# A change to a kernel

A Trainium2 kernel in Tile. Each change is traced through the code before it is run; then its result is given, and at the end why.

## The inputs

From the reference program:

~~~python
D_MODEL = 1024
BATCH = 1
SEQ = 512
DEPTH = 1
HEAD_DIM = 64
D_ATTN = D_MODEL // 2
D_RWKV = D_MODEL - D_ATTN
N_Q_HEADS = D_ATTN // HEAD_DIM
N_KV_HEADS = max(1, N_Q_HEADS // 4)
Q_PER_KV = N_Q_HEADS // N_KV_HEADS
D_KV = N_KV_HEADS * HEAD_DIM
WINDOW = 128
BLOCK = 128
N_BUCKETS = 32
MAX_DISTANCE = 128
N_RWKV_HEADS = D_RWKV // HEAD_DIM
LORA_DECAY = 64
LORA_ICLR = 64
LORA_GATE = 128
RWKV_COLS = 3 * D_RWKV + LORA_DECAY + LORA_ICLR + LORA_GATE
RWKV_SPLITS = (D_RWKV, 2 * D_RWKV, 3 * D_RWKV, 3 * D_RWKV + LORA_DECAY, 3 * D_RWKV + LORA_DECAY + LORA_ICLR)
D_IN = D_ATTN + 2 * D_KV + RWKV_COLS
D_FF = 4 * D_MODEL
CONV_WIDTH = 3
NORM_EPS = 1e-6
GN_EPS = 64e-5
NEG_INF = -1e30
DEPTH_2 = 2
ROT_DIM = HEAD_DIM // 4
ROPE_THETA = 500000.0
Q_BLOCK = 128
EPS = 1e-6
FOX_HEADS = D_MODEL // (2 * HEAD_DIM)
FOX_WIDTH = FOX_HEADS * HEAD_DIM
FOX_FGATE_BIAS = 3.0
DIFF_V_DIM = 2 * HEAD_DIM
DIFF_HEADS = D_MODEL // (2 * DIFF_V_DIM)
DSA_NOPE = HEAD_DIM - ROT_DIM
def setup_inputs(seed=0):
    out = dict(first_inputs(seed))
    for name, value in second_inputs(seed + 1).items():
        if name != "x":
            out[name + "_2"] = value
    return out
def setup_inputs(seed=0):
    import zlib
    import numpy as np
    out = dict(_drawn_inputs(seed))
    spreads = {}
    factors = {'norm_mix_post': 2.691,
     'norm_ffn_pre': 2.943,
     'norm_ffn_post': 3.988,
     'sinks': 4.297,
     'ln_x_g': 3.039,
     'attn_norm_2': 3.798,
     'ffn_norm_2': 4.288,
     'final_norm_2': 2.848,
     'ev_fgate_b_2': 5.496,
     'ev_lambda_q1_2': 3.653,
     'ev_lambda_k1_2': 2.684,
     'ev_subln_2': 7.25,
     'od_kv_norm_2': 8.0,
     'ffn_conv_b_2': 4.213}
    for name, (base, spread) in spreads.items():
        noise = np.random.default_rng([zlib.crc32(name.encode()), seed]).standard_normal(out[name].shape)
        drawn = base * np.exp(spread * noise) if base else spread * noise
        out[name] = __import__('jax').numpy.asarray(drawn.astype(out[name].dtype))
    for name, factor in factors.items():
        out[name] = (out[name] * factor).astype(out[name].dtype)
    return out
~~~

## The kernel

This version passes the check below. Parts that the changes do not touch are left out, as marked.

~~~python
import math
from contextlib import ExitStack, contextmanager
import numpy as np
import concourse.bass as bass
import concourse.tile as tile
from concourse import mybir
from concourse._compat import with_exitstack
F32 = mybir.dt.float32
F32R = mybir.dt.float32r
BF16 = mybir.dt.bfloat16
I32 = mybir.dt.int32
AF = mybir.ActivationFunctionType
OP = mybir.AluOpType
AX = mybir.AxisListType
PSUM = bass.MemoryType.PSUM
DRAM = bass.MemoryType.DRAM
CFG = {'order': 'D0 PK A0 D1 Q0 Q1 I0 A1 I1 J0 B0 Q2 S0 Q3 D2 A2 J1 I2 S1 B1 S2 J2 D3 s0 S3 A3 I3 r1 J3 s2 s1 B2 s3 B3 r0 r2 r3 F', 'inv': 'VVVV', 'rt': 'G', 'bt': 'G', 'bh': 'G', 'kh': 'G', 'kk': 'V', 't1': 'V', 'th': 'G', 'at': 'A', 'ti': 'A', 'sh': 'V', 'bb': 'bbbs', 'ob': 'onno', 'fa': 2, 'oa': 2, 'yc': [1, 1], 'xc': [1, 1], 'xa': ['GVGGGGVV', 'GVGGVGGV'], 'ev': 0, 'mb': 'qqb', 'fb': 'qqb', 'rc': 1, 'xm': [('ld', 'cs', 'th', 'dec')], 'xf': [('z', 'z', 'z', 'z')], 'mp': 'on', 'fp': 'os', 'rkv': 5, 'wo0': 0, 'wo1': 0, 'up': 0, 'wi': 0, 'spare': '', 'ahead': 'bno|a', 'hpi': 200, 'uact': 'A'}
P = 128
S = 512
D = 1024
NB = 4
# ... lines 22 to 34 left out
M2 = {"ot": 7, "cT": 4, "aq": 3, "ak": 3, "avt": 3, "p": 4, "pT": 3, "PT": 4, "on": 2, "pre": 2}
M3 = {"ot": 4, "pre": 2, "rtmp": 1, "isc": 3, "irl": 1, "selb": 3, "kf": 4, "vd": 4, "PT": 3,
      "sq": 2, "sk": 2, "svt": 2, "e": 3, "sg": 2, "cq": 4, "w3": 3}
# ... lines 38 to 41 left out
def _pv_layout():
    at = 0
    for name, n in (("n_mix_pre", 8), ("n_mix_post", 8), ("n_ffn_pre", 8), ("n_ffn_post", 8), ("shift", 14),
                    ("w0", 4), ("a0", 4), ("k_k", 4), ("k_a", 4), ("r_k", 4), ("ln_g", 4), ("ln_b", 4),
# ... lines 46 to 51 left out
class K:
# ... lines 53 to 68 left out
    def slot(self, name, shape=(P, S), dt=F32, tag=None):
        self.n += 1
        tag = tag or name
        if tag in GLOBAL:
            return self.xp.tile(list(shape), dt, name=f"{name}_{self.n}", tag=tag, bufs=GLOBAL[tag])
        return self.t.tile(list(shape), dt, name=f"{name}_{self.n}", tag=tag, bufs=self.bufs.get(tag, 1))
    def small(self, name, n, dt=F32):
        self.n += 1
        return self.t.tile([P, n], dt, name=f"{name}_{self.n}", tag="s_" + name, bufs=self.bufs.get("s_" + name, 2))
# ... lines 78 to 95 left out
    def pstr(self, tag="tr"):
        if tag == "tr":
            self.nt += 1
            tag = "n" if self.held else "na"[self.nt % 2]
        return self.bank(tag)
# ... lines 101 to 113 left out
    def split(self, x, name):
        nc = self.nc
        hi, lo = self.slot(name + "h", dt=F32R), self.slot(name + "l", dt=F32R)
        nc.scalar.activation(hi, x, AF.Copy)
        nc.vector.tensor_tensor(lo, x, hi.bitcast(F32), op=OP.subtract)
        return hi, lo
    def rsqrt(self, v, n):
        nc = self.nc
        i, y, h, t = self.small("ri", n, I32), self.small("ry", n), self.small("rh", n), self.small("rt", n)
        nc.vector.tensor_scalar(i, v.bitcast(I32), 1, None, op0=OP.logical_shift_right)
        nc.vector.tensor_scalar(y.bitcast(I32), i, -1, 0x5F3759DF, op0=OP.mult, op1=OP.add)
        nc.vector.tensor_scalar(h, v, -0.5, None, op0=OP.mult)
        for _ in range(3):
            nc.vector.tensor_tensor(t, y, y, op=OP.mult)
            nc.vector.tensor_tensor(t, t, h, op=OP.mult)
            nc.vector.scalar_tensor_tensor(y, t, 1.5, y, op0=OP.add, op1=OP.mult)
        return y
    def bcast_rows(self, y, ptag="tr"):
        q = self.pstr(ptag)
        for b in range(y.shape[1]):
            self.nc.tensor.transpose(q[:, b * P:(b + 1) * P], y[:, b:b + 1].to_broadcast([P, P]), self.ident)
        return q
    def squares(self, xs, chains=1, tag=None):
# ... lines 137 to 139 left out
        for m, x in enumerate(xs):
            sq = self.slot("nsq", tag=tag)[:, :w]
            nc.scalar.activation(sq, x, AF.Square)
            if m < chains or m == len(xs) - 1:
                heads.append(sq)
            else:
                acc = heads[m % chains]
                (nc.gpsimd if m % chains == 0 else nc.vector).tensor_tensor(acc, acc, sq, op=OP.add)
        return heads
    def sums(self, ss, b0, heads):
        for b in range(heads[0].shape[1] // P):
            for i, sq in enumerate(heads):
                self.nc.tensor.matmul(ss[:, b0 + b:b0 + b + 1], sq[:, b * P:(b + 1) * P], self.ones[:, 0:1],
                                      start=(i == 0), stop=(i == len(heads) - 1))
    def inv_norm(self, ss, nb, n, eps, ptag="tr"):
        v = self.small("v", nb)
        self.nc.vector.tensor_scalar(v, ss[:, :nb], 1.0 / n, eps, op0=OP.mult, op1=OP.add)
        return self.bcast_rows(self.rsqrt(v, nb), ptag)
    def inv_rms(self, xs, eps, ptag="tr", chains=1, spare=None):
        ss = self.pstr(ptag)
# ... lines 160 to 164 left out
    def scale(self, x, t, gm, cols=(0, S)):
# ... lines 166 to 168 left out
        nc.scalar.activation(hi, x[:, c0:c1], AF.Identity, scale=gm)
        nc.vector.scalar_tensor_tensor(lo, x[:, c0:c1], gm, hi.bitcast(F32), op0=OP.mult, op1=OP.subtract)
    def scaled(self, xs, g):
        out = self.scaled_tiles()
        for m, x in enumerate(xs):
            self.scale(x, out[m], self.pv[:, g + m:g + m + 1])
# ... lines 175 to 177 left out
    def keep(self, q):
        bc = self.slot("bc")
        self.nc.scalar.activation(bc, q, AF.Copy)
# ... lines 181 to 208 left out
    def to_rows(self, x, name, ptag="tr"):
        nc = self.nc
        q = self.pstr(ptag)
        for b in range(NB):
            nc.tensor.transpose(q[:, b * P:(b + 1) * P], x[:, b * P:(b + 1) * P], self.ident)
        o = self.slot(name)
        nc.scalar.activation(o, q, AF.Copy)
        return o
    def ffn(self, x, h, up, down, cw, nf, chunks, act, done, bc=None, parts=((0, S),), mid=None, before=None, after=None):
# ... lines 218 to 222 left out
        for ci, (f0, f1) in enumerate(chunks):
# ... lines 224 to 226 left out
            for f in range(f0, f1):
                z = []
                for part in range(2):
# ... lines 230 to 235 left out
                    nc.scalar.activation(y, v, AF.Identity, bias=col(3), scale=col(2))
# ... lines 237 to 257 left out
            for m in range(8):
                q = self.psq()
                self.dense(q, down, g)
                if ci == 0:
                    acc[m] = self.slot("acc")
                    nc.scalar.activation(acc[m], q, AF.Copy)
# ... lines 264 to 338 left out
class Stream:
# ... lines 340 to 358 left out
    def unit(self, tags=None):
# ... lines 360 to 369 left out
        for i, (a, b) in enumerate(zip(hi, lo)):
            part = raw[:, i * n:(i + 1) * n]
            nc.scalar.activation(a, part, AF.Copy)
            (nc.gpsimd if self.pool > 0 else nc.vector).tensor_tensor(b, part, a.bitcast(F32), op=OP.subtract)
# ... lines 374 to 378 left out
def post_add(k, x, y, g, eps, cols, h, g2, i):
    nc = k.nc
    bc = k.inv_rms(y, eps, chains=CFG["yc"][i])
    def apply():
        for m in range(8):
            yc, xc = y[m], x[m][:, cols[0]:cols[1]]
            nc.vector.scalar_tensor_tensor(yc, yc, k.pv[:, g + m:g + m + 1], bc, op0=OP.mult, op1=OP.mult)
            (nc.vector if CFG["xa"][i][m] == "V" else nc.gpsimd).tensor_tensor(xc, xc, yc, op=OP.add)
            k.scale(x[m], h[m], k.pv[:, g2 + m:g2 + m + 1], cols)
    return apply
def boundary(k, x, h, st, applies, banks, tags, post, more=None):
# ... lines 390 to 392 left out
    for i, cols in enumerate(HALVES):
# ... lines 394 to 398 left out
        heads.append(k.squares([t[:, c0:c1] for t in x], CFG["xc"][i], tags[i]))
    st.ready += qs
    ss = k.pstr()
# ... lines 402 to 406 left out
M1 = {"u": 2, "rkv": 5, "bon": 2, "aab": 2, "vt": 2, "bht": 2, "kht": 2, "ar": 2, "RT": 1, "rq": 2, "rwo": 2,
# ... lines 408 to 445 left out
def gate_weights(k, I):
# ... lines 447 to 451 left out
    nc.scalar.activation(wz[:, :, 0:8], wf, AF.Copy)
    nc.vector.tensor_tensor(wz[:, :, 8:16], wf, wz[:, :, 0:8].bitcast(F32), op=OP.subtract)
# ... lines 454 to 466 left out
def first_mixer(k, I):
    nc = k.nc
    pv = k.pv
    C = 64
    def pcol(name, i):
        return pv[:, PV[name] + i:PV[name] + i + 1]
    om = k.small("om", 14)
    nc.vector.tensor_scalar(om, pv[:, PV["shift"]:PV["shift"] + 14], -1.0, 1.0, op0=OP.mult, op1=OP.add)
    hw0 = k.small("hw0", 4)
    nc.vector.tensor_scalar(hw0, pv[:, PV["w0"]:PV["w0"] + 4], 0.5, None, op0=OP.mult)
    ha0 = k.small("ha0", 4)
    nc.vector.tensor_scalar(ha0, pv[:, PV["a0"]:PV["a0"] + 4], 0.5, None, op0=OP.mult)
    hka = k.small("hka", 8)
# ... lines 480 to 494 left out
    blk1 = k.slot("blk1", (P, P + 2))
    nc.sync.dma_start(blk1, I["c_blk"])
    reset = k.slot("reset")
    nc.gpsimd.memset(reset, 1.0)
    nc.gpsimd.memset(reset.rearrange("p (c t) -> p c t", t=C)[:, :, 0:1], 0.0)
    tinit = k.slot("tinit", (P, 8, 32))
    nc.sync.dma_start(tinit, I["c_tinit"])
    msk = k.slot("msk", (P, 2, C))
# ... lines 503 to 510 left out
    def swa_table():
        oh, rb = k.slot("sws"), k.small("rb", 8)
        nc.gpsimd.dma_start(oh[:32, :384], I["c_onehot"])
        nc.gpsimd.dma_start(rb[:32], I["rel_bias"])
        q = k.pstr("a")
# ... lines 516 to 524 left out
        sk = k.small("sink", 8)
        nc.gpsimd.dma_start(sk, I["sinks"].partition_broadcast(P))
        nsk = k.small("nsink", 8)
        nc.vector.tensor_scalar(nsk, sk, -1.0, None, op0=OP.mult)
        SW.update(sink=sk, nsink=nsk, J=J, scr=scr)
    def shifted(i, name):
# ... lines 531 to 534 left out
        nc.scalar.activation(y, u, AF.Identity, scale=om[:, i:i + 1])
        nc.vector.scalar_tensor_tensor(y[:, 1:], u[:, :S - 1], pcol("shift", i), y[:, 1:], op0=OP.mult, op1=OP.add)
# ... lines 537 to 541 left out
    nc.scalar.activation(sg, sg, AF.Tanh, scale=0.5)
# ... lines 543 to 546 left out
    def chunks(t):
        return t.rearrange("p (c t) -> p c t", t=C)
# ... lines 549 to 551 left out
    def stage_a(j):
        r, kt, v = DP[j]
        q = k.pss()
        nc.tensor.matmul(q, lora[0:64, j * P:(j + 1) * P], z[0:64], start=True, stop=True)
        ld = k.slot("ld")
        nc.scalar.activation(ld, q, AF.Tanh, bias=hw0[:, j:j + 1], scale=0.5)
        nc.vector.tensor_scalar(ld, ld, -0.5 * KAPPA, -0.5 * KAPPA, op0=OP.mult, op1=OP.add)
        cs = k.slot("cs")
        nc.vector.tensor_tensor_scan(cs, reset, ld, 0.0, op0=OP.mult, op1=OP.add)
        q = k.pss()
        nc.tensor.matmul(q, lora[64:128, j * P:(j + 1) * P], z[64:128], start=True, stop=True)
        th = k.slot("th")
        nc.scalar.activation(th, q, AF.Tanh, bias=ha0[:, j:j + 1], scale=0.5)
        dec, inv = k.slot("dec"), ld
        nc.scalar.activation(dec, cs, AF.Exp)
        nc.scalar.activation(inv, cs, AF.Exp, scale=-1.0)
        kk, sq = k.slot("kk"), k.slot("ksq")
        (nc.scalar.activation(kk, kt, AF.Copy, scale=pcol("k_k", j)) if CFG["kk"] == "A" else E("kk").tensor_scalar(kk, kt, pcol("k_k", j), None, op0=OP.mult))
        nc.scalar.activation(sq, kk, AF.Square)
        n2 = k.pss()
        for b in range(NB):
            nc.tensor.matmul(n2[:, 2 * b:2 * b + 2], sq[:, b * P:(b + 1) * P], blk1[:, P:P + 2], start=True, stop=True)
        nv = k.small("nv", 8)
        nc.vector.tensor_scalar(nv, n2[:, :8], 1e-24, None, op0=OP.max)
        y = k.rsqrt(nv, 8)
        wide = k.slot("kti", (P, 8, 64))
        nc.vector.tensor_copy(wide, y[:, :, None].to_broadcast([P, 8, 64]))
        bc = k.pss()
        for b in range(NB):
            nc.tensor.transpose(bc[:, b * P:(b + 1) * P], wide[:, 2 * b:2 * b + 2].rearrange("p a b -> p (a b)"), k.ident)
        nc.vector.tensor_tensor(kk, kk, bc, op=OP.mult)
        kk3, dec3 = chunks(kk), chunks(dec)
        ar = k.slot("ar", (P, 8, 2, C))
        at3, rt = ar[:, :, 0], ar[:, :, 1]
        nc.vector.scalar_tensor_tensor(at3[:, :, 1:], kk3[:, :, 1:], -1.0, dec3[:, :, :C - 1], op0=OP.mult, op1=OP.mult)
        nc.vector.tensor_scalar(at3[:, :, 0:1], kk3[:, :, 0:1], -1.0, None, op0=OP.mult)
        E("rt").tensor_tensor(rt, chunks(r), dec3, op=OP.mult)
        t1 = k.slot("t1")
        (nc.scalar.activation(t1, th, AF.Identity, scale=hka[:, j:j + 1], bias=hka[:, 4 + j:5 + j]) if CFG["t1"] == "A" else E("t1").tensor_scalar(t1, th, hka[:, j:j + 1], hka[:, 4 + j:5 + j], op0=OP.mult, op1=OP.add))
        nc.vector.scalar_tensor_tensor(kt, t1, 1.0, kt, op0=OP.add, op1=OP.mult)
        E("th").tensor_scalar(th, th, 0.5, 0.5, op0=OP.mult, op1=OP.add)
        bt, kti = sq, k.slot("kti")
        E("bt").tensor_tensor(bt, kk, th, op=OP.mult)
        nc.vector.tensor_tensor(bt, bt, inv, op=OP.mult)
        nc.vector.tensor_tensor(kti, kt, inv, op=OP.mult)
        rk = t1
        nc.vector.scalar_tensor_tensor(rk, r, pcol("r_k", j), kt, op0=OP.mult, op1=OP.mult)
        q = k.pss()
        nc.tensor.matmul(q, blk1[:, :P], rk, start=True, stop=True)
        bon = k.slot("bon")
        nc.vector.tensor_tensor(bon, v, q, op=OP.mult)
        last = dec3[:, :, C - 1:C].to_broadcast([P, 8, C])
        bh, kh = th, kk
        E("bh").tensor_tensor(chunks(bh), chunks(bt), last, op=OP.mult)
        E("kh").tensor_tensor(chunks(kh), chunks(kti), last, op=OP.mult)
        pc = k.small("pc", 8)
        nc.vector.tensor_copy(pc, dec3[:, :, C - 1])
        aab, aak = k.slot("aab", (P, 8, C)), k.slot("aak", (P, 8, C))
        aq = [k.slot("x", (P, 4, 2, C)) for _ in range(2)]
        before, upto = msk[:, 0:1].to_broadcast([P, 2, C]), msk[:, None, 1:2].to_broadcast([P, 2, 2, C])
        for i in range(2):
            for hh in range(2):
                hs = slice(64 * hh, 64 * hh + 64)
                q = k.pss()
                for b2 in range(2):
                    for c in range(2):
                        cs_ = slice(64 * c, 64 * c + 64)
                        ch = 4 * i + 2 * b2 + c
                        ts_ = slice(ch * C, ch * C + C)
                        both = ar[hs, ch].rearrange("p a t -> p (a t)")
                        nc.tensor.matmul(q[cs_, 256 * b2:256 * b2 + 128], bt[hs, ts_], both, start=True, stop=True)
                        nc.tensor.matmul(q[cs_, 256 * b2 + 128:256 * b2 + 256], kti[hs, ts_], both, start=True, stop=True)
                q4 = q.rearrange("p (u m t) -> p u m t", m=4, t=C)
                us = slice(4 * i + hh, 4 * i + 4, 2)
                nc.vector.tensor_tensor(aab[:, us], q4[:, :, 0], before, op=OP.mult)
                nc.vector.tensor_tensor(aak[:, us], q4[:, :, 2], before, op=OP.mult)
                nc.vector.tensor_tensor(aq[i][:, hh:4:2], q4[:, :, 1:4:2], upto, op=OP.mult)
        vt, bht, kht = k.to_rows(v, "vt", "s"), k.to_rows(bh, "bht", "s"), k.to_rows(kh, "kht", "s")
        X = [k.slot("x", (P, 4, 2, 64)) for _ in range(2)]
        q = k.pss()
        at = cs
        (nc.scalar.activation(chunks(at), at3, AF.Copy) if CFG["at"] == "A" else E("at").tensor_copy(chunks(at), at3))
        for b in range(NB):
            nc.tensor.transpose(q[:, b * P:(b + 1) * P], at[:, b * P:(b + 1) * P], k.ident)
        q2 = k.pss()
        for c in range(2):
            cs_ = slice(64 * c, 64 * c + 64)
            for u in range(8):
                nc.tensor.matmul(q2[cs_, u * 64:(u + 1) * 64], aak[cs_, u], vt[cs_, u * 64:(u + 1) * 64], start=True, stop=True)
        for i in range(2):
            nc.scalar.activation(X[i][:, :, 0], q[:, i * 256:(i + 1) * 256].rearrange("p (u d) -> p u d", d=64), AF.Copy)
            nc.scalar.activation(X[i][:, :, 1], q2[:, i * 256:(i + 1) * 256].rearrange("p (u d) -> p u d", d=64), AF.Copy)
        R[j] = dict(aab=aab, aq=aq, vt=vt, bht=bht, kht=kht, X=X, ar=ar, bon=bon, pc=pc)
    def inverse_rows(j):
        s2 = k.dr.tile([4, 32, 8, 32], F32, name=f"s2_{j}")
        M, T = k.slot("invm", (P, 32, 32)), k.slot("invt", (P, 8, 32))
        (nc.scalar.activation(T, tinit, AF.Copy) if CFG["ti"] == "A" else E("ti").tensor_copy(T, tinit))
        ab = R[j]["aab"]
        for o in (32, 96):
            nc.scalar.activation(ab[o:o + 32, :, 0:32], ab[o:o + 32, :, 32:64], AF.Copy)
        nc.vector.transpose(out=M, in_=ab[:, :, 0:32].rearrange("r u c -> r c u")[:, :, None, :].to_broadcast([P, 32, 4, 8]))
        tmp = k.slot("invp", (P, 256))
        for s in range(31):
            a, t = s // 4 + 1, 31 - s
            tv = tmp[:, :a * t].rearrange("p (a t) -> p a t", t=t)
            E("inv", j).tensor_tensor(tv, T[:, :a, s:s + 1].to_broadcast([P, a, t]),
                                    M[:, s + 1:, s:s + 1].rearrange("p t o -> p o t").to_broadcast([P, a, t]), op=OP.mult)
            E("inv", j).tensor_tensor(T[:, :a, s + 1:], T[:, :a, s + 1:], tv, op=OP.add)
        for g in range(4):
            nc.sync.dma_start(s2[g].rearrange("(i g) u c -> (g u) i c", g=4), T[32 * g:32 * g + 32])
        RT = k.slot("RT", (P, 8, P))
        nc.gpsimd.memset(RT, 0.0)
        for s4 in range(4):
            nc.sync.dma_start(RT[32 * s4:32 * s4 + 32, :, 32 * s4:32 * s4 + 32], s2[s4])
        R[j]["RT"] = RT
    def b_bank(j):
        return CFG["bb"][j]
    def o_bank(j):
        return CFG["ob"][j]
    def inverse_join(j):
        RT, ab = R[j]["RT"], R[j]["aab"]
        Rc = k.slot("rq", (P, 8, 32))
        for c in range(2):
            o = 64 * c
            nc.vector.transpose(out=Rc[o:o + 32], in_=RT[o:o + 32, :, o:o + 32])
        q = k.pstr(b_bank(j))
        for c in range(2):
            o = 64 * c
            for u in range(8):
                nc.tensor.matmul(q[o + 32:o + 64, u * 32:(u + 1) * 32], ab[o:o + 32, u, 32:64], Rc[o:o + 32, u],
                                 start=True, stop=True, tile_position=(o, o + 32))
        Q = k.slot("rq", (P, 8, 32))
        for c in range(2):
            o = 64 * c + 32
            nc.scalar.activation(Q[o:o + 32], q[o:o + 32, :256].rearrange("p (u a) -> p u a", a=32), AF.Copy)
        q = k.pstr(b_bank(j))
        for c in range(2):
            o = 64 * c
            for u in range(8):
                nc.tensor.matmul(q[o:o + 32, u * 32:(u + 1) * 32], Q[o + 32:o + 64, u],
                                 RT[o + 32:o + 64, u, o + 32:o + 64], start=True, stop=True,
                                 tile_position=(o + 32, o))
        for c in range(2):
            o = 64 * c
            nc.scalar.activation(RT[o:o + 32, :, o + 32:o + 64],
                                 q[o:o + 32, :256].rearrange("p (u a) -> p u a", a=32), AF.Copy)
    RW = {}
    F = [k.slot("F", (P, 4, P)) for _ in range(2)]
    for f in F:
        nc.gpsimd.memset(f, 0.0)
    def stage_b(j):
        r = R[j]
        aq, vt, bht, kht, ar = r["aq"], r["vt"], r["bht"], r["kht"], r["ar"]
        WU = r["X"]
        for i in range(2):
            q = k.pstr(b_bank(j))
            for u in range(4):
                nc.tensor.matmul(q[:, u * P:(u + 1) * P], r["RT"][:, 4 * i + u], WU[i][:, u].rearrange("p a d -> p (a d)"),
                                 start=True, stop=True)
            nc.scalar.activation(WU[i], q.rearrange("p (u a d) -> p u a d", a=2, d=64), AF.Copy)
# ... lines 712 to 720 stand in the diff
                    nc.tensor.matmul(q[hs, 256 + b * 64:320 + b * 64], WU[u // 4][cs_, u % 4, 0], bht[cs_, u * 64:(u + 1) * 64],
                                     start=True, stop=True)
            g4 = ar[:, c:8:2, 1]
            nc.vector.tensor_tensor(g4, g4, q[:, :256].rearrange("p (b t) -> p b t", t=64), op=OP.add)
            for hh in range(2):
                hs = slice(64 * hh, 64 * hh + 64)
                for i in range(2):
                    nc.scalar.activation(F[i][hs, c:4:2, hs], q[hs, 256 + i * 128:384 + i * 128].rearrange("p (b d) -> p b d", d=64),
                                         AF.Copy)
        qo = k.pstr(o_bank(j))
        S0 = None
        for ch in range(8):
            b, c = divmod(ch, 2)
            cs_ = slice(64 * c, 64 * c + 64)
            if ch < 7:
                q = k.pstr(b_bank(j))
                if ch:
                    nc.tensor.matmul(q[:, :P], F[ch // 4][:, ch % 4], S0, start=True, stop=True)
                for hh in range(2):
                    u = 2 * b + hh
                    hs = slice(64 * hh, 64 * hh + 64)
                    nc.tensor.matmul(q[hs, hs], kht[cs_, u * 64:(u + 1) * 64], vt[cs_, u * 64:(u + 1) * 64],
                                     start=(ch == 0), stop=False, skip_group_check=True)
                    nc.tensor.matmul(q[hs, hs], bht[cs_, u * 64:(u + 1) * 64], WU[u // 4][cs_, u % 4, 1],
                                     start=False, stop=True, skip_group_check=True)
                S1 = k.slot("ST", (P, P))
                if ch == 0:
                    nc.gpsimd.memset(S1, 0.0)
                    for hh in range(2):
                        hs = slice(64 * hh, 64 * hh + 64)
# ... lines 751 to 783 stand in the diff
        nc.vector.tensor_tensor(t, t, q, op=OP.mult)
        k.dump(f"rw{j}", t)
        RW[j] = t
    def swa(j):
        kt, vt, qt = SW["k"], SW["v"], SW["q", j]
        rv = k.slot("sws", (P, 2, 256))
        for g in range(2):
            src = SW["scr"][j + 4 * g]
            nc.gpsimd.dma_start(rv[:, g], bass.AP(tensor=src.tensor, offset=src.offset, ap=[[1, P], [1, 256]]))
        q = k.pstr("a")
        nc.tensor.matmul(q, SW["J"], rv.rearrange("p g k -> p (g k)"), start=True, stop=True)
        bias = k.slot("swb", (P, 2, 256))
        nc.scalar.activation(bias, q.rearrange("p (g k) -> p g k", g=2), AF.Copy)
        sk, nk_ = SW["sink"][:, j:j + 5:4], SW["nsink"][:, j:j + 5:4]
        es, ls = k.small("es", 8), k.small("ls", 8)
        o = k.pso()
        def probs(b):
            k0 = max(b - 1, 0)
            nk = (b + 1 - k0) * P
            s = k.slot("sws", (P, 2, 256))
            for g in range(2):
                gs = slice(64 * g, 64 * g + 64)
                q = k.pstr("a")
                nc.tensor.matmul(q[:, :nk], qt[gs, b * P:(b + 1) * P], kt[gs, k0 * P:k0 * P + nk], start=True, stop=True)
                nc.vector.tensor_tensor(s[:, g, :nk], q[:, :nk], bias[:, g, 256 - nk:], op=OP.add)
            mx = es[:, 2 * b:2 * b + 2]
            nc.vector.tensor_reduce(mx, s[:, :, :nk], axis=AX.X, op=OP.max, negate=True)
            nc.vector.tensor_tensor(mx, mx, nk_, op=OP.min)
            for g in range(2):
                i = 2 * b + g
                nc.scalar.activation(s[:, g, :nk], s[:, g, :nk], AF.Exp, bias=mx[:, g:g + 1], accum_out=ls[:, i:i + 1])
            return s
        def values(b, s):
            k0 = max(b - 1, 0)
            nn = b + 1 - k0
            nk = nn * P
            q = k.pstr("a")
            for g in range(2):
                for kb in range(nn):
                    nc.tensor.transpose(q[:, (g * nn + kb) * P:(g * nn + kb + 1) * P], s[:, g, kb * P:(kb + 1) * P], k.ident)
            pT = k.slot("swp")
            nc.scalar.activation(pT[:, :2 * nk], q[:, :2 * nk], AF.Copy)
            for g in range(2):
                for kb in range(nn):
                    nc.tensor.matmul(o[:, (2 * b + g) * 64:(2 * b + g + 1) * 64], pT[:, (g * nn + kb) * P:(g * nn + kb + 1) * P],
                                     vt[:, (k0 + kb) * P + 64 * g:(k0 + kb) * P + 64 * g + 64], start=(kb == 0), stop=(kb == nn - 1))
        prev = probs(0)
        for b in range(NB):
            cur = prev
            if b + 1 < NB:
                prev = probs(b + 1)
            values(b, cur)
        nc.vector.tensor_tensor(es.rearrange("p (b g) -> p b g", g=2), es.rearrange("p (b g) -> p b g", g=2),
                                sk[:, None, :].to_broadcast([P, NB, 2]), op=OP.add)
        nc.scalar.activation(es, es, AF.Exp)
        nc.vector.tensor_tensor(ls, ls, es, op=OP.add)
        nc.vector.reciprocal(ls, ls)
        t = k.slot("swp", (P, 8, 64))
        nc.vector.tensor_tensor(t, o.rearrange("p (u d) -> p u d", d=64), ls[:, :, None].to_broadcast([P, 8, 64]), op=OP.mult)
        tf = t.rearrange("p u d -> p (u d)")
        q = k.pstr("a")
        for b in range(NB):
            nc.tensor.transpose(q[:, b * P:(b + 1) * P], tf[:, b * P:(b + 1) * P], k.ident)
        nc.scalar.activation(qt, q, AF.Copy)
    wo = k.stream(I["w_out"])
    y = []
    def out_first():
        rhs = [oT[j] for j in range(6)]
        for m in range(8):
            q = k.proj(wo, rhs)
            t = k.slot(("u", "u", "rkv", "rkv", "rkv", "rkv", "rkv", "kti")[m])
            nc.scalar.activation(t, q, AF.Copy)
            y.append(t)
    for tok in CFG["order"].split():
        o, j = tok[0], tok[1:]
        if tok == "PK":
            swa_proj()
        elif o == "F":
            out_first()
        elif o == "I" and CFG["hpi"]:
# ... lines 864 to 887 left out
def finish_rows(k, o, scale=None, tag="h", on="on", ptag="tr"):
# ... lines 889 to 891 left out
    if scale is not None:
        nc.vector.tensor_tensor(t, o3, scale[:, :, None].to_broadcast([P, 8, 64]), op=OP.mult)
    else:
        nc.scalar.activation(t, o3, AF.Copy)
    tf = t.rearrange("p u d -> p (u d)")
    q = k.pstr(ptag)
    for b in range(NB):
        nc.tensor.transpose(q[:, b * P:(b + 1) * P], tf[:, b * P:(b + 1) * P], k.ident)
    return k.split(q, tag)
def rope_tables(k, I, tag):
# ... lines 902 to 914 left out
    nc.vector.tensor_scalar(n, n, 12582912.0, None, op0=OP.subtract)
# ... lines 916 to 919 left out
    nc.scalar.activation(k.sin, ang, AF.Sin, scale=inv[:, 1:2])
# ... lines 921 to 923 left out
    nc.scalar.activation(k.cos, t, AF.Sin, scale=-1.0, bias=half)
# ... lines 925 to 935 left out
def rope(k, q, name, bc, scale=None):
    nc = k.nc
    x = evac(k, q, "pre", bc, scale)
    q = k.pstr()
# ... lines 940 to 945 left out
def evac(k, q, name, bc, scale=None):
    t = k.slot(name)
    if scale is None:
        k.nc.vector.tensor_tensor(t, q, bc, op=OP.mult)
    else:
        k.nc.vector.scalar_tensor_tensor(t, q, scale, bc, op0=OP.mult, op1=OP.mult)
    return t
def plain(k, q, name):
    t = k.slot(name)
    k.nc.scalar.activation(t, q, AF.Copy)
    return t
def scores(k, qq, qt, kt, b, alone=False):
    n = (b + 1) * P
    for hh in range(2):
        hs = slice(64 * hh, 64 * hh + 64)
        k.nc.tensor.matmul(qq[:, hh, :n], qt[hs, b * P:(b + 1) * P], kt[hs, :n], start=True, stop=alone)
def masks(k, qq, mask, at, n):
    for hh in range(2):
        k.nc.tensor.matmul(qq[:, hh, at:n], k.identb, mask, start=False, stop=True)
def rows_T(k, p, b, i, tag="pT"):
    nc = k.nc
    q = k.pstr()
    for kb in range(b + 1):
        nc.tensor.transpose(q[:, kb * P:(kb + 1) * P], p[:, kb * P:(kb + 1) * P], k.ident)
# ... lines 970 to 973 left out
    else:
        nc.scalar.activation(t[:, :n], q[:, :n], AF.Copy)
    return t
def put_T(k, p, b, i, pt, both=False):
    nc = k.nc
    q = k.pstr()
    for kb in range(b + 1):
        nc.tensor.transpose(q[:, kb * P:(kb + 1) * P], p[:, kb * P:(kb + 1) * P], k.ident)
# ... lines 982 to 984 left out
    else:
        nc.scalar.activation(dst, src, AF.Copy)
def values(k, pts, v):
    o = k.pso()
    for kb in range(NB):
        for hh in range(2):
            k.nc.tensor.matmul(o[64 * hh:64 * hh + 64, kb * P:], v(kb, hh), pts[hh][:, 4 * kb:3 * kb + NB].rearrange("p c t -> p (c t)"), start=(kb == 0),
                               stop=(kb == NB - 1), skip_group_check=True)
    return o
def divided(k, o, ls, name, later, put):
    nc = k.nc
    rl = k.small("rl", 8)
    nc.vector.reciprocal(rl, ls)
    wide = k.slot("wide", (P, 8, 64))
    nc.gpsimd.tensor_copy(wide, rl[:, :, None].to_broadcast([P, 8, 64]))
    def turn():
        q = k.pstr()
        for b in range(NB):
            nc.tensor.transpose(q[:, b * P:(b + 1) * P], wide[:, 2 * b:2 * b + 2].rearrange("p a d -> p (a d)"), k.ident)
        w = k.slot("wide")
        nc.scalar.activation(w, q, AF.Copy)
# ... lines 1006 to 1013 left out
def rope_late(k, fill, q, name, bc, scale, put):
    nc = k.nc
    x = evac(k, q, "pre", bc, scale)
    def turn():
        q = k.pstr()
# ... lines 1019 to 1033 left out
def even_layer(k, I, x, h, st, bc, q):
# ... lines 1035 to 1048 left out
    def fox_proj(j):
        fill.project(st, h, lambda q: qkv[j].update(q=evac(k, q, "aq", bc, 0.125)))
        fill.project(st, h, lambda q: qkv[j].update(k=evac(k, q, "ak", bc)))
        fill.project(st, h, lambda q: rows_late(k, fill, evac(k, q, "av", bc), "avt", lambda v: qkv[j].update(v=v)))
    def fox(j, n_fill):
        qt, kt, vt = (qkv[j][c] for c in "qkv")
        ls8 = k.small("ls8", 8)
# ... lines 1056 to 1061 left out
        for b in range(NB):
# ... lines 1063 to 1070 left out
            nm = k.small("nm", 2)
            nc.vector.tensor_reduce(nm, qq[:, :, :n], axis=AX.X, op=OP.max, negate=True)
            ps = []
            for hh in range(2):
                p = k.slot("p")
                nc.scalar.activation(p[:, :n], qq[:, hh, :n], AF.Exp, bias=nm[:, hh:hh + 1], accum_out=ls8[:, 2 * b + hh:2 * b + hh + 1])
# ... lines 1077 to 1082 left out
        def out():
            o = values(k, pts, lambda kb, hh: vt[:, kb * P + 64 * hh:kb * P + 64 * hh + 64])
# ... lines 1085 to 1091 left out
    pr, l2, lam = k.slot("pr", (P, 2, 64)), k.small("l2", 2), k.small("lam", 1)
    nc.vector.tensor_tensor(pr, lv[:, 0:4:2], lv[:, 1:4:2], op=OP.mult)
    nc.vector.tensor_reduce(l2, pr, axis=AX.X, op=OP.add)
    nc.scalar.activation(l2, l2, AF.Exp)
    lam_init = 0.8 - 0.6 * math.exp(-0.3 * 0)
    nc.vector.tensor_tensor(lam, l2[:, 1:2], l2[:, 0:1], op=OP.subtract)
    nc.vector.tensor_scalar(lam, lam, lam_init, None, op0=OP.subtract)
    sub = k.small("sub", 1)
    nc.vector.tensor_scalar(sub, pv1(k, "subln"), 1.0 - lam_init, None, op0=OP.mult)
    def diff_proj(j):
        fill.project(st, h, lambda q: rope_late(k, fill, q, "aq", bc, 0.125, lambda t: qkv[4 + j].update(q=t)))
        fill.project(st, h, lambda q: rope_late(k, fill, q, "ak", bc, None, lambda t: qkv[4 + j].update(k=t)))
        fill.project(st, h, lambda q: rows_late(k, fill, evac(k, q, "av", bc), "avt", lambda v: qkv[4 + j].update(v=v)))
    def diff(j, n_fill):
        qt, kt, vt = (qkv[4 + j][c] for c in "qkv")
        ls1 = k.small("ls1", 4)
        acc = []
        def av(b, pT):
# ... lines 1110 to 1112 left out
            for kb in range(b + 1):
                nc.tensor.matmul(o[:, b * P:(b + 1) * P], pT[:, kb * P:(kb + 1) * P], vt[:, kb * P:(kb + 1) * P],
                                 start=(kb == 0), stop=(kb == b))
            if b == NB - 1:
# ... lines 1117 to 1120 left out
        def finish():
            rl = k.small("rl", 4)
            nc.vector.reciprocal(rl, ls1)
            t = k.slot("on", (P, NB, P))
            nc.vector.tensor_tensor(t, acc[0].rearrange("p (b d) -> p b d", d=P), rl[:, :, None].to_broadcast([P, NB, P]), op=OP.mult)
            sq, va = k.slot("osq", (P, NB, P)), k.small("va", 4)
            for b in range(NB):
                nc.scalar.activation(sq[:, b], t[:, b], AF.Square, accum_out=va[:, b:b + 1])
            nc.vector.tensor_scalar(va, va, 1.0 / P, 1e-6, op0=OP.mult, op1=OP.add)
            y = k.rsqrt(va, 4)
            nc.vector.tensor_tensor(t, t, y[:, :, None].to_broadcast([P, NB, P]), op=OP.mult)
            def turn():
                q = k.pstr()
                for b in range(NB):
                    nc.tensor.transpose(q[:, b * P:(b + 1) * P], t[:, b], k.ident)
                if j < 3:
                    ot = k.slot("ot")
                    nc.scalar.activation(ot, q, AF.Identity, scale=sub)
                else:
                    hi, lo = k.slot("hh", dt=F32R), k.slot("hl", dt=F32R)
                    nc.scalar.activation(hi, q, AF.Identity, scale=sub)
                    nc.vector.scalar_tensor_tensor(lo, q, sub, hi.bitcast(F32), op0=OP.mult, op1=OP.subtract)
# ... lines 1143 to 1146 left out
        for b in range(NB):
            n = (b + 1) * P
            ps, l12 = [], k.small("l12", 2)
# ... lines 1150 to 1152 left out
            nm = k.small("nm", 2)
            nc.vector.tensor_reduce(nm, qq[:, :, :n], axis=AX.X, op=OP.max, negate=True)
            for hh in range(2):
                p = k.slot("p")
                nc.scalar.activation(p[:, :n], qq[:, hh, :n], AF.Exp, bias=nm[:, hh:hh + 1],
# ... lines 1158 to 1169 left out
    with k.tc.manual_schedule(engines={mybir.EngineType.PE}):
# ... lines 1171 to 1184 left out
        q = k.pstr()
        for b in range(NB):
            nc.tensor.transpose(q[:, b * 16:(b + 1) * 16], ft[:16, b * P:(b + 1) * P], k.ident[:16, :16])
        fill.run(EV_LEAD)
        with k.tc.high_priority(HURRY):
            fb = k.small("fb", 8)
            nc.sync.dma_start(fb, I["fgate_b"].partition_broadcast(P))
            zr = k.small("zr", 64)
            nc.scalar.activation(zr, q[:, :64], AF.Copy)
            z = k.small("z", 32)
# ... lines 1195 to 1197 left out
            nc.vector.tensor_tensor(z3, z3, fb[:, None, :].to_broadcast([P, NB, 8]), op=OP.add)
            az, e, den, s1, s2, lf = (k.small(n, 32) for n in ("az", "e", "den", "s1", "s2", "lf"))
# ... lines 1200 to 1210 left out
            nc.vector.scalar_tensor_tensor(lf, z, 0.0, lf, op0=OP.min, op1=OP.subtract)
            pb = k.small("pb", 32)
            nc.gpsimd.memset(pb[:, 0:8], 0.0)
            for b in range(1, NB):
                nc.vector.tensor_tensor(pb[:, 8 * b:8 * b + 8], pb[:, 8 * b - 8:8 * b], lf[:, 8 * b - 8:8 * b], op=OP.add)
        q = k.pstr()
        nc.tensor.matmul(q[:, :32], k.tri, lf, start=True, stop=False)
        nc.tensor.matmul(q[:, :32], k.ones, pb, start=False, stop=True)
        cc, ch, cl = k.small("cc", 32), k.small("ch", 32, F32R), k.small("cl", 32)
        nc.scalar.activation(cc, q[:, :32], AF.Copy)
        nc.scalar.activation(ch, cc, AF.Copy)
        nc.vector.tensor_tensor(cl, cc, ch.bitcast(F32), op=OP.subtract)
        fill.run(2)
        c4 = [a.rearrange("p (b g i) -> p g b i", g=2, i=4) for a in (ch.bitcast(F32), cl)]
        srcs = []
        for g in range(2):
            L, Rr = k.slot("cL", (P, NB, 4, 32)), k.slot("cR", (P, NB, 4, 32))
# ... lines 1228 to 1236 left out
        for src, dst in srcs:
            q = k.pstr()
            for b in range(NB):
                nc.tensor.transpose(q[:, b * P:(b + 1) * P], src[:, b].rearrange("p i r -> p (i r)"), k.ident)
            t = k.slot("cT", dt=F32R)
            nc.scalar.activation(t, q, AF.Copy)
# ... lines 1243 to 1264 left out
def odd_layer(k, I, x):
# ... lines 1266 to 1273 left out
    nc.scalar.activation(ikd[0:64], t0[0:64], AF.Copy)
    nc.scalar.activation(ikd[64:128], t0[0:64], AF.Copy)
    q = k.pstr()
    for b in range(NB):
        nc.tensor.transpose(q[:, b * P:(b + 1) * P], t0[:, b * P:(b + 1) * P], k.ident)
    iw = k.small("iw", 16)
    nc.scalar.activation(iw.rearrange("p (b i) -> p b i", i=4), q.rearrange("p (b c) -> p b c", c=P)[:, :, 80:84], AF.Copy, scale=0.5)
    iq = [rope(k, k.proj(st, h), "kf", bc) for _ in range(2)]
    sel = {}
    for b in range(1, NB):
# ... lines 1284 to 1305 left out
    for j in range(4):
        q = k.pstr()
# ... lines 1308 to 1311 left out
    for b in range(NB):
        q = k.pstr()
# ... lines 1314 to 1316 left out
    def topk(b):
        n = (b + 1) * P
        sc = sel[b]
        def one(r):
            m8 = k.small("m8", 8)
# ... lines 1322 to 1334 left out
    def sb_proj(j):
        fill.project(st, h, lambda q: qkv[j].update(q=evac(k, q, "sq", bc, 0.125)))
# ... lines 1337 to 1340 left out
    def stick(j, n_fill):
        qt, kt, vt = (qkv[j][c] for c in "qkv")
# ... lines 1343 to 1348 left out
        for b in range(NB):
# ... lines 1350 to 1354 left out
            nc.scalar.activation(r[:, :, :n], qq[:, :, :n], AF.Sigmoid, scale=-1.0)
# ... lines 1356 to 1366 left out
        def out():
            o = values(k, pts, lambda kb, hh: vt[:, kb * P + 64 * hh:kb * P + 64 * hh + 64])
# ... lines 1369 to 1376 left out
    def dsa(j, n_fill):
        qt, kt = cq[j], kfull[j]
        ls8 = k.small("ls8", 8)
# ... lines 1380 to 1385 left out
        for b in range(NB):
# ... lines 1387 to 1390 left out
            nm = k.small("nm", 2)
            nc.vector.tensor_reduce(nm, qq[:, :, :n], axis=AX.X, op=OP.max, negate=True)
            p = k.slot("e", (P, 2, S))
            for hh in range(2):
                nc.scalar.activation(p[:, hh, :n], qq[:, hh, :n], AF.Exp, bias=nm[:, hh:hh + 1], accum_out=ls8[:, 2 * b + hh:2 * b + hh + 1])
# ... lines 1396 to 1438 left out
def ffn2(k, I, x, layer, out=None):
    nc = k.nc
    def done(m, q, acc, cols):
        xc = x[m][:, cols[0]:cols[1]]
        nc.gpsimd.tensor_tensor(xc, xc, acc, op=OP.add)
        nc.vector.tensor_tensor(xc, xc, q, op=OP.add)
# ... lines 1445 to 1465 left out
def net(ctx, tc, I, out, dbg=None, stages=(1, 2, 3)):
    nc = tc.nc
    k = K(tc, ctx, dbg)
    k.ident = k.const("ident", I["c_ident"])
# ... lines 1470 to 1474 left out
    nc.vector.tensor_copy(k.identb, k.ident)
# ... lines 1476 to 1514 left out
def layout(inp):
# ... lines 1516 to 1534 left out
    out["w_out"] = np.concatenate([_units(wo[perm[h]], [128 * m + r(128) for m in range(8)]) for h in (slice(0, 768), slice(768, 1024))])
# ... lines 1536 to 1543 left out
    halves = lambda w, hs: np.concatenate([_units(w[h], [t(0, m) for m in range(8)]) for h in hs])
    out["ev_w_out"] = halves(a["ev_w_out_2"][0], (slice(0, 512), slice(512, 1024)))
# ... lines 1546 to 1548 left out
    out["od_w_out"] = halves(a["od_w_out_2"][0], (slice(512, 1024), slice(0, 512)))
# ... lines 1550 to 1622 left out
    I = {n: nc.dram_tensor(f"in_{n}", v.shape, mybir.dt.from_np(v.dtype), kind="ExternalInput").ap()
         for n, v in arrays.items()}
# ... lines 1625 to 1630 left out
~~~

## The check

Each version is built for the chip and then run in the instruction-level simulator with its race detector on. The run must end, and the outputs must be finite and agree with the reference within bounds. A version can fail by a data race, a semaphore race, a deadlock, NaN or inf, wrong values, a read of memory that it has not written, or a refusal by the build. The simulator fills memory that was never written with NaN and refuses most reads of bytes that still belong to an earlier tile. Tile gives a tile its slot at its first write; tiles of one tag take their slots in the order in which the code first writes them, while other ready work may be reordered; a deadlock over slots is found when the kernel is built. The race detector takes semaphore waits and drains, with what follows from them, as order. Queue order serves between TensorE's matmuls and transposes, except in the row-tile case below; on another engine it does not order a compute instruction's write after an earlier compute instruction's read, whatever the distance. It also counts as data races, when nothing orders them, two engines on one PSUM bank and 32-partition quadrant, reads included; two matmuls from different row tiles of one tiling mode into one bank and quadrant; and two Pool instructions in which different Q7 cores both read or both write the same 16 partitions, the cores being counted from each operand's start partition. A wait on an engine's compute instruction covers its earlier compute instructions. Most reads of SBUF or PSUM bytes last written under another tensor's name are refused, padding included.

## Change 1, to the kernel above

~~~diff
--- before.py
+++ after.py
@@ -712,9 +712,9 @@
         for c in range(2):
             cs_ = slice(64 * c, 64 * c + 64)
             q = k.pstr(b_bank(j))
-            for hh in range(2):
-                hs = slice(64 * hh, 64 * hh + 64)
-                for b in range(NB):
+            for b in range(NB):
+                for hh in range(2):
+                    hs = slice(64 * hh, 64 * hh + 64)
                     u = 2 * b + hh
                     nc.tensor.matmul(q[hs, b * 64:(b + 1) * 64], WU[u // 4][cs_, u % 4, 0], aq[u // 4][cs_, u % 4, 0],
                                      start=True, stop=True)
@@ -751,33 +751,36 @@
                         nc.vector.tensor_copy(S1[hs, hs], q[hs, hs])
                 else:
                     nc.vector.scalar_tensor_tensor(S1, S0, r["pc"][:, ch:ch + 1], q[:, :P], op0=OP.mult, op1=OP.add)
+            ts_ = slice(ch * C, ch * C + C)
             if ch:
-                nc.tensor.matmul(qo[cs_, b * P:(b + 1) * P], ar[:, ch, 1], S0, start=True, stop=True)
-            for hh in range(2):
-                u = 2 * b + hh
-                o = qo[cs_, u * 64:(u + 1) * 64]
-                nc.tensor.matmul(o, aq[u // 4][cs_, u % 4, 0], WU[u // 4][cs_, u % 4, 1], start=(ch == 0), stop=False,
-                                 skip_group_check=True)
-                nc.tensor.matmul(o, aq[u // 4][cs_, u % 4, 1], vt[cs_, u * 64:(u + 1) * 64], start=False,
-                                 stop=True, skip_group_check=True)
+                nc.tensor.matmul(qo[:, ts_], S0, ar[:, ch, 1], start=True, stop=False, skip_group_check=True)
+            for i in range(2):
+                for hh in range(2):
+                    u = 2 * b + hh
+                    lhs = vt[cs_, u * 64:(u + 1) * 64] if i else WU[u // 4][cs_, u % 4, 1]
+                    nc.tensor.matmul(qo[64 * hh:64 * hh + 64, ts_], lhs, aq[u // 4][cs_, u % 4, i], start=(ch == 0 and i == 0),
+                                     stop=(i == 1), skip_group_check=True)
             S0 = S1
-        q3 = qo.rearrange("p (u d) -> p u d", d=64)
-        mu = k.small("mu", 8)
-        nc.vector.tensor_reduce(mu, q3, axis=AX.X, op=OP.add)
-        nc.vector.tensor_scalar(mu, mu, 1.0 / 64, None, op0=OP.mult)
-        xc, sq = k.slot("xc", (P, 8, 64)), k.slot("xq", (P, 8, 64))
-        nc.vector.tensor_tensor(xc, q3, mu[:, :, None].to_broadcast([P, 8, 64]), op=OP.subtract)
+        xc, sq = k.slot("xc"), k.slot("xq")
+        nc.scalar.activation(xc, qo, AF.Copy)
+        q = k.pstr(b_bank(j))
+        nc.tensor.matmul(q, blk1[:, :P], xc, start=True, stop=True)
+        nc.vector.scalar_tensor_tensor(xc, q, -1.0 / 64, xc, op0=OP.mult, op1=OP.add)
         nc.scalar.activation(sq, xc, AF.Square)
-        va = k.small("va", 8)
-        nc.vector.tensor_reduce(va, sq, axis=AX.X, op=OP.add)
-        nc.vector.tensor_scalar(va, va, 1.0 / 64, 64e-5, op0=OP.mult, op1=OP.add)
-        y = k.rsqrt(va, 8)
-        nc.vector.tensor_tensor(xc, xc, y[:, :, None].to_broadcast([P, 8, 64]), op=OP.mult)
         q = k.pstr(b_bank(j))
         for b in range(NB):
-            nc.tensor.transpose(q[:, b * P:(b + 1) * P], xc[:, 2 * b:2 * b + 2].rearrange("p a d -> p (a d)"), k.ident)
+            nc.tensor.matmul(q[:, 2 * b:2 * b + 2], sq[:, b * P:(b + 1) * P], blk1[:, P:P + 2], start=True, stop=True)
+        va = k.small("va", 8)
+        nc.vector.tensor_scalar(va, q[:, :8], 1.0 / 64, 64e-5, op0=OP.mult, op1=OP.add)
+        y = k.rsqrt(va, 8)
+        wide = k.slot("xq", (P, 8, 64))
+        (nc.vector if j == 3 else nc.gpsimd).tensor_copy(wide, y[:, :, None].to_broadcast([P, 8, 64]))
+        q = k.pstr(b_bank(j))
+        for b in range(NB):
+            nc.tensor.transpose(q[:, b * P:(b + 1) * P], wide[:, 2 * b:2 * b + 2].rearrange("p a d -> p (a d)"), k.ident)
+        nc.vector.tensor_tensor(xc, xc, q, op=OP.mult)
         t = k.slot("rwo")
-        nc.scalar.activation(t, q, AF.Identity, bias=pcol("ln_b", j), scale=pcol("ln_g", j))
+        nc.scalar.activation(t, xc, AF.Identity, bias=pcol("ln_b", j), scale=pcol("ln_g", j))
         nc.gpsimd.tensor_tensor(t, t, r["bon"], op=OP.add)
         q = k.pstr(b_bank(j))
         nc.tensor.matmul(q, gup[:, j * P:(j + 1) * P], sg, start=True, stop=True)
~~~

### Trace

1. The diff, hunk by hunk.
- Hunk 1 swaps the `hh` and `b` loops of the first matmul block in `stage_b`. Bank `b_bank(j)`, operands and columns are unchanged.
- Hunk 2a turns the output matmuls into `qo` around. `S0`, `WU[..,1]` and `vt` become stationary, `ar[:, ch, 1]` and `aq` moving. The output goes to `qo[64*hh:64*hh+64, ts_]`, with features on partitions and tokens on columns. The `S0` matmul gets `stop=False, skip_group_check=True`.
- Hunk 2b replaces the group norm. It adds a ScalarE copy of `qo` into `xc` [128,512], a mean by matmul with `blk1[:, :P]`, a variance by matmul with `blk1[:, P:P+2]`, a new tile `wide` of tag `xq`, and transposes of `wide`. The tile `mu` is removed. One stage now takes two more PSUM tiles from `b_bank(j)`.

2. Hunk 1. With c fixed, `cs_` is fixed, so all 16 matmuls read partitions 64c to 64c+63, which is one row tile. Each has `start=True, stop=True` and its own columns within its partition half, `b*64` or `256+b*64`. The Trainium skill, page "PSUM — Partial Sum Buffer", states that a first matmul clears bits, not data. Nothing accumulates here, so the new order gives the same bytes.

3. Shapes and arithmetic of hunk 2a. The old matmul computed `ar[:, ch, 1]`ᵀ·`S0`, [64 tokens, 128]. The new one computes `S0`ᵀ·`ar[:, ch, 1]`, [128, 64], its transpose, into `qo[:, ts_]`. The old head terms were `aq[..,0]`ᵀ·`WU[..,1]` and `aq[..,1]`ᵀ·`vt`. The new i=0 pairs `WU` with `aq[..,0]` and i=1 pairs `vt` with `aq[..,1]`, so both are the exact transposes. Head hh lands on partitions 64hh onward, as the block-diagonal `S0` places it. Columns run 0:64 for ch=0, 192:256 for ch=3 and 448:512 for ch=7, and 512 fp32 fill one 2 KiB bank.

4. Written-bits of `qo`.
- ch=0: i=0, hh=0 starts and clears quadrants 0-1. i=0, hh=1 starts and clears quadrants 2-3 only. The i=1 matmuls add on columns 0:64, whose bits are set in both halves.
- ch=1: the `S0` matmul starts on 128 partitions, clears all four quadrants and sets columns 64:128. Columns 0:64 are finished and keep their data. The four head matmuls add.
- ch=7 repeats this on 448:512.

All 128×512 elements are written before the copy into `xc`, and every sum is right.

5. Row tiles in the `qo` bank. Do two matmuls from different row tiles of one mode reach the same bank and quadrant?
- Old code: the head matmuls' output was `qo[cs_, ...]` with operands at `cs_`. In the 64×64 mode row tile 0 wrote quadrants 0-1 only and row tile 64 wrote quadrants 2-3 only, so the two never met.
- New code, ch=0 (c=0): the operands `WU[0][0:64, ..]` and `aq[0][0:64, ..]` are a 64×64 tile at row 0. The outputs are `qo[0:64, 0:64]` and `qo[64:128, 0:64]`, all four quadrants.
- New code, ch=1 (c=1): the operands sit at partitions 64:128, a 64×64 tile at row 64. The outputs are `qo[0:64, 64:128]` and `qo[64:128, 64:128]`, the same bank and the same four quadrants.
- The row tile alternates on each trip through ch=7, which makes seven such neighbouring pairs per j.

The PSUM page already named states that different row tiles cannot use one bank at the same time, whatever the columns, and that software must synchronise them. The check counts this pair as a data race and does not accept queue order across row tiles.

6. What could order the pair? The ch=1 head matmuls follow `matmul(qo[:, ts_], S0, ar[:, 1, 1])`, which needs `S1` of ch=0. That tile comes from `tensor_copy(S1[hs, hs], q[hs, hs])` on VectorE, which waits on the state matmuls into `q`. A wait on a TensorE instruction covers its earlier ones. In the code the state matmuls of ch=0 stand before the `qo` matmuls of ch=0, so this wait does not cover them.
- For ch=3, `S1` of ch=2 waits on the state matmuls of ch=2. These precede the `qo` matmuls of ch=2, so the wait covers `qo` of ch=1 at most, which has the same row tile as ch=3.
- For ch=7, `S1` of ch=6 likewise leaves out `qo` of ch=6.

The state `q` is a fresh tile on each trip, which gives it its own bank or a release wait. `qo` is one tile for all eight trips, and no engine reads it until after the loop. The full 128-row `S0` matmul between the groups is neither a wait nor a drain, and it writes other columns than the earlier group.

7. Can reordering close the gap? Tile may move ready work. To be covered, `qo` of ch must be queued before the state matmuls of ch. For ch=0 that is possible, since those matmuls need no state. For ch≥1 both groups become ready on the same `S0`, the state matmuls are written first, and the order would have to flip on every trip of all four j. No printed line asks for that, and two TensorE writes into one tile get queue order only. The pair stays unordered.

8. The norm. `blk1[:, :P]` is used in `stage_a` for a per-head sum over partitions (`matmul(q, blk1[:, :P], rk)`); its contents are left out. With that use, `q*(-1/64) + xc` removes the mean, with one PSUM input on VectorE. The variance matmuls give `q[token, 2b+hh]`, and columns 0:8 are all written before `q[:, :8]` is read. The transpose of `wide[:, 2b:2b+2]` puts partition 64hh+d at column 128b+token, which matches `xc`. `ln_g` and `ln_b` are per-partition scalars, as before.

9. Slots and engines. `sq` is last read by the variance matmuls, and `wide` is written after `rsqrt`, which follows them. One `xq` slot is therefore enough. `xc` and `xq` stay at 2 KiB per partition. The GpSimd copy reads `y` and writes `wide`, both in SBUF from partition 0, so it is legal. Each new PSUM tile has its reader before the next tile's first write, and no slot cycle appears.

10. Weighing. Shapes, written-bits, arithmetic and slots close in steps 2 to 4, 8 and 9. No printed operand breaks a build rule. The open fault is in steps 5 to 7: 64×64 matmuls from row tiles 0 and 64 write the same bank and quadrants of `qo` on neighbouring trips with no covering wait. The forecast is a data race, first met in the chunk loop of `stage_b(0)`.

Verdict before the run: it fails with a data race (chance of passing: 17 in 100).

### Result

The version failed with a data race.

~~~text
PsumBankConflict: PSUM bank conflict (core 0): PE WRITE(o_174_1266) and the earlier PE WRITE(o_174_1266) both use PSUM bank 4, partitions 0-31, and nothing orders them: the earlier instruction is PE instruction #605 and engine PE is only synchronized with PE instructions through #601. PSUM collision: two Tensor Engine matmuls from different row tiles (stationary operands at SBUF partitions 64 and 0, tiling mode 64x64) write the same PSUM bank quadrant (partitions 0-63 and 0-63) without ordering. The PE array runs different row tiles of one tiling mode concurrently; on trn2 this is NRT error 1004 (PSUM_COLLISION) at 4 or more fp32 columns per matmul and silently wrong sums at 1-2 columns.
Prior Instruction I-1291 :  PE Matmult out=[dt.float32@o_174_1266_set+64:[[512, 64], [1, 64]]] in=[dt.float32@x_107_562_set+32832:[[512, 64], [1, 64]], dt.float32@vt_109_617_set+32768:[[512, 64], [1, 64]]] start_tensor_calc=False stop_tensor_calc=True tile_size=(64, 64) tile_position=(64, 0) 
Current Instruction I-1302 :  PE Matmult out=[dt.float32@o_174_1266_set+128:[[512, 64], [1, 64]]] in=[dt.float32@x_107_562_set+256:[[512, 64], [1, 64]], dt.float32@x_112_633_set+320:[[512, 64], [1, 64]]] start_tensor_calc=False stop_tensor_calc=False tile_size=(64, 64) tile_position=(0, 0) 
~~~

## Trying a fix

Steps 5 and 6 found this: I-1291 is the ch=1 `vt` matmul at row tile 64, I-1302 the ch=2 `WU` matmul at row tile 0. The wait through #601 leaves out #605. Writing `qo` before each state update lets the next `S0` wait cover it.

~~~diff
--- before.py
+++ after.py
@@ -733,4 +733,13 @@
             b, c = divmod(ch, 2)
             cs_ = slice(64 * c, 64 * c + 64)
+            ts_ = slice(ch * C, ch * C + C)
+            if ch:
+                nc.tensor.matmul(qo[:, ts_], S0, ar[:, ch, 1], start=True, stop=False, skip_group_check=True)
+            for i in range(2):
+                for hh in range(2):
+                    u = 2 * b + hh
+                    lhs = vt[cs_, u * 64:(u + 1) * 64] if i else WU[u // 4][cs_, u % 4, 1]
+                    nc.tensor.matmul(qo[64 * hh:64 * hh + 64, ts_], lhs, aq[u // 4][cs_, u % 4, i], start=(ch == 0 and i == 0),
+                                     stop=(i == 1), skip_group_check=True)
             if ch < 7:
                 q = k.pstr(b_bank(j))
@@ -752,13 +761,4 @@
                 else:
                     nc.vector.scalar_tensor_tensor(S1, S0, r["pc"][:, ch:ch + 1], q[:, :P], op0=OP.mult, op1=OP.add)
-            ts_ = slice(ch * C, ch * C + C)
-            if ch:
-                nc.tensor.matmul(qo[:, ts_], S0, ar[:, ch, 1], start=True, stop=False, skip_group_check=True)
-            for i in range(2):
-                for hh in range(2):
-                    u = 2 * b + hh
-                    lhs = vt[cs_, u * 64:(u + 1) * 64] if i else WU[u // 4][cs_, u % 4, 1]
-                    nc.tensor.matmul(qo[64 * hh:64 * hh + 64, ts_], lhs, aq[u // 4][cs_, u % 4, i], start=(ch == 0 and i == 0),
-                                     stop=(i == 1), skip_group_check=True)
             S0 = S1
         xc, sq = k.slot("xc"), k.slot("xq")
~~~

If the queue keeps the written order, the state matmuls follow each chunk's `qo` matmuls, VectorE waits for them before making `S1`, and the next `S0` matmul waits for `S1`. All seven transitions are then covered, with no new tile. The risk is reordering: a late slot for `qo` could let the state matmuls of ch=0 or ch=1 go first. A fault in the new norm could also still be hidden. Chance of passing: 68 in 100.

The patched version passed the check.

The run confirms that the patched version passes, new norm included; it was not run on a chip. The patch cures the fault, since the `S1` wait now covers each chunk's `qo` matmuls. It gives up queueing the state matmuls ahead of them and keeps the whole change. No printed line forces that order, so it holds as scheduled here. Hunk 1 and the norm were not tested alone.

## Why change 1 failed

The rule stands in the message and in the Trainium skill, page "PSUM — Partial Sum Buffer": writes from different row tiles of one tiling mode into one bank and quadrant collide unless something orders them. The page measured error 1004 from four fp32 columns per matmul, and these write 64 (not run on a chip). In the original kernel the head matmuls' output `qo[cs_, ...]` tied each row tile of the 64×64 mode to its own two quadrants.

The trace in hindsight. Step 5 decided it, with the right cause, and step 6 rightly found that the wait on `S1` leaves out the previous trip's `qo` matmuls.

Step 7 is false in "the order would have to flip on every trip". Trips ch=0 to 6 have state matmuls, seven of eight, and `qo` of ch=7 needs no cover. Step 1 is false in calling the swapped block the first matmul block in `stage_b`: the matmuls that read `r["RT"]`, whose results are copied back into `WU`, stand before it. Nothing in the verdict rests on either.

The message names ch=1 against ch=2, not the ch=0 and ch=1 pair worked first in steps 5 and 6. That pair was likely ordered by the reordering that step 7 allowed for ch=0.

Step 8 rested on the left-out contents of `blk1`, step 9 on left-out PSUM pool lines. The race ended the first run before the norm's values were checked. The patched version keeps the norm and its tiles and passed, which bears out both steps as far as the check reaches.

To carry over. When a change to row-tiled matmuls lets different row tiles reach the same output partitions, as this swap of operands does, list row tile and output quadrants per trip for each PSUM tile. Two row tiles of one tiling mode on one bank and quadrant need a wait or drain, direct or through another engine, that covers the earlier matmul.
